# A change to a kernel

A Trainium2 kernel in raw Bass. Each change is traced through the code before it is run; then its result is given, and at the end why.

## The inputs

From the reference program:

~~~python
D_MODEL = 1024
BATCH = 1
SEQ = 512
DEPTH = 1
A_HEADS = 8
A_KV_HEADS = 2
A_HEAD_DIM = 64
IDX_HEADS = 8
IDX_DIM = 64
TOPK_MAX = 256
B_HEADS = 8
B_HEAD_DIM = 64
A_WIDTH = A_HEADS * A_HEAD_DIM
B_WIDTH = B_HEADS * B_HEAD_DIM
MIX_WIDTH = A_WIDTH + B_WIDTH
A_KV_WIDTH = A_KV_HEADS * A_HEAD_DIM
IDX_Q_WIDTH = IDX_HEADS * IDX_DIM
IN_SPLITS = (A_WIDTH, A_KV_WIDTH, A_KV_WIDTH, IDX_Q_WIDTH, IDX_DIM, IDX_HEADS,
             B_WIDTH, B_WIDTH, B_WIDTH, B_HEADS)
IN_COLS = sum(IN_SPLITS)
Q_BLOCK = 128
N_GROUPS = 4
EXPERTS_PER_GROUP = 8
N_EXPERTS = N_GROUPS * EXPERTS_PER_GROUP
TOPK_EXPERT = 2
D_FF_EXPERT = D_MODEL // 4
N_MOD = 6
EPS = 1e-6
GRID_W = 64
CTX_LEN = 256
N_ADA = 6
DIFF_HEADS = 8
DIFF_DH = 64
Q_W = 2 * DIFF_HEADS * DIFF_DH
K_W = 2 * DIFF_HEADS * DIFF_DH
V_W = DIFF_HEADS * 2 * DIFF_DH
ATTN_OUT = V_W
Q_BLK = 128
ROPE_BASE = 10000.0
SGU_CHUNK = 128
SGU_GROUPS = 8
SGU_W = 1024
SGU_GROUP_W = SGU_W // SGU_GROUPS
Z_W = 2 * SGU_W
PEER_HEADS = 8
def setup_inputs(seed=0):
    out = dict(first_inputs(seed))
    for name, value in second_inputs(seed + 1).items():
        if name != "x":
            out[name + "_2"] = value
    return out
def setup_inputs(seed=0):
    import zlib
    import numpy as np
    out = dict(_drawn_inputs(seed))
    spreads = {}
    factors = {'g_out_a': 6.637,
     'g_out_b': 6.79,
     'g_ffn': 6.056,
     'b_group': 8.0,
     'b_router': 6.998,
     'g_final': 3.298,
     'g_pre_mix_2': 6.171,
     'g_post_mix_2': 8.0,
     'g_pre_ffn_2': 2.774,
     'g_post_ffn_2': 64.0,
     'b_gate_2': 8.0,
     'lambda_q1_2': 4.559,
     'lambda_k1_2': 3.015,
     'lambda_q2_2': 8.0,
     'lambda_k2_2': 8.0,
     'subln_g_2': 50.168,
     'sgu_ln_g_2': 21.702,
     'sgu_ln_b_2': 21.769,
     'sgu_b_2': 21.757}
    for name, (base, spread) in spreads.items():
        noise = np.random.default_rng([zlib.crc32(name.encode()), seed]).standard_normal(out[name].shape)
        drawn = base * np.exp(spread * noise) if base else spread * noise
        out[name] = __import__('jax').numpy.asarray(drawn.astype(out[name].dtype))
    for name, factor in factors.items():
        out[name] = (out[name] * factor).astype(out[name].dtype)
    return out
~~~

## The kernel

This version passes the check below. Parts that the changes do not touch are left out, as marked.

~~~python
import math
from contextlib import ExitStack
import numpy as np
import concourse.bass as bass
import concourse.mybir as mybir
F32 = mybir.dt.float32
F32R = mybir.dt.float32r
U32 = mybir.dt.uint32
BF16 = mybir.dt.bfloat16
ACT = mybir.ActivationFunctionType
ALU = mybir.AluOpType
AX = mybir.AxisListType
P = 128
SEQ, D = 512, 1024
CTX = 256
KC = D // P
TT = SEQ // P
BANK = 512
SLOTS, TILE = 4, 2048
EPS, LN_EPS = 1e-6, 1e-5
HEADS, DH = 8, 64
TOPK = min(256, SEQ // 4)
GROUPS, PER_GROUP = 4, 8
EXPERTS, FF = GROUPS * PER_GROUP, D // 4
HALF = P // 2
EXTRA = 2 * SEQ // HALF
STEPS = (EXPERTS + EXTRA) // 2
DOUBLES = EXPERTS - STEPS
NO_PICK = 2 * SEQ
DIFF_HEADS = 8
KEYS = CTX + SEQ
KT = KEYS // P
LAMBDA_INIT = 0.2
SGU_GROUPS = 8
PEER_HEADS, PEER_KEYS, PEER_TOPK = 8, 128, 16
LOW_ROWS = 32
PAIRS = PEER_HEADS * PEER_TOPK
BATCHES = PEER_KEYS // 2
SPAN = 64
DENSE = SEQ - P
CHOICE_LOOPS = (0, 3, 6, 8, 10)
ROW_SLOTS, MORE_SLOTS = 3, 7
EARLY_DOTS, GATE_DOTS = 50, 104
CHANGE_DOTS = GATE_DOTS + 4
QUARTERS = 4
MASKED, FILL, TAKEN = -1e30, -1e38, -3e38
TAKEN_BELOW = -2e38
AQ, IQ, BQ, BK, AK, IK = 0, 4, 8, 12, 16, 17
FM_CHUNKS = 18
SMALL = 144
G_MIX, G_OUT, G_FFN, G_FINAL, G_PRE_MIX, G_POST_MIX, G_PRE_FFN, G_POST_FFN = range(0, 64, 8)
B_GATE, SUBLN, LAMBDA, N_VECS = 64, 80, 81, 85
N_MOD = 6 * KC
ADA_C, ADA_B1, ADA_B2, N_ADA = 0, 24, 24 + N_MOD, 24 + 2 * N_MOD
SHIFT_1, SCALE_1, GATE_1, SHIFT_2, SCALE_2, GATE_2 = range(0, N_MOD, KC)
STAGES = [("ada1", 8), ("in1", 11), ("out1", 4), ("z2", 8), ("gate2", 8), ("branch_sgu2", 4),
          ("qk2", 8), ("v2", 4), ("branch_attn2", 4), ("out2", 4), ("query", 8), ("peer", PEER_KEYS)]
FIRST = {}
N_TILES = 0
for _name, _n in STAGES:
    FIRST[_name] = N_TILES
    N_TILES += _n
COUNT = dict(STAGES)
MOD_SLOTS = 3
RSTD_BANK = 6
CUM_BANK = 0
SPANS = D // BANK
# ... lines 68 to 73 stand in the diff
    def __init__(self, sem, left):
        self.sem, self.left = sem, left
    def at(self, n):
        return self.sem, self.left + n
class Steps:
    def __init__(self, eng, sem):
        self.eng, self.sem, self.n = eng, sem, 0
    def __call__(self, ins):
        ins.then_inc(self.sem, 1)
        self.n += 1
        self.eng.wait_ge(self.sem, self.n)
def wait_tile(k, pe, n):
    pe.wait_ge(k.tile_loaded[n % SLOTS], 16 * (n // SLOTS + 1))
def slot(k, n):
    return k.ring[:, n % SLOTS, :]
def stream(k, sp, first, count):
    for n in range(first, first + count):
        sp.wait_ge(k.w_ready, split_number(n) + 1)
        sp.dma_start(slot(k, n + SLOTS), k.weights[n + SLOTS]).then_inc(k.tile_loaded[n % SLOTS], 16)
def split_number(n):
    return n - FIRST["in1"]
def parts(k, n):
    return k.w_hi[:, split_number(n) % 2], k.w_lo[:, split_number(n) % 2]
def wait_split(k, pe, n):
    pe.wait_ge(k.w_ready, split_number(n) + 1)
# ... lines 99 to 108 stand in the diff
    high_part(k, act, first + i + 1)
def low_parts(k, pool, first, count):
    for i in range(count):
        low_part(k, pool, first + i + 1)
def split_products(k, out, hi, lo, x_hi, x_lo, start, stop):
    k.nc.tensor.matmul(out, hi, x_hi, start=start, stop=False)
    k.nc.tensor.matmul(out, hi, x_lo, start=False, stop=False)
    return k.nc.tensor.matmul(out, lo, x_hi, start=False, stop=stop)
def split_stage(k, source):
    nc = k.nc
    high = k.activation_high
    turn, k.activations = k.activations, k.activations + 1
    with nc.Block(no_gpsimd_drain=True) as block:
        @block.scalar
        def _(act):
            for c in range(KC):
                nc.scalar.activation(k.h_hi[:, c], source[:, c], ACT.Copy).then_inc(high, 1)
        @block.vector
        def _(dve):
            for c in range(KC):
                dve.wait_ge(high, KC * turn + c + 1)
                nc.vector.tensor_tensor(k.h_lo[:, c], source[:, c], k.h_hi[:, c].bitcast(F32), ALU.subtract)
def stage_loads(k, count):
    earlier, k.stage_load_count = k.stage_load_count, k.stage_load_count + 16 * count
    return k.stage_loaded, earlier
def start_stage(k):
    nc = k.nc
    tile_used, cond_ready, rows_copied, turned, diagonal_ready = (
        k.sem(f"ada_{s}") for s in ("tile_used", "cond_ready", "rows_copied", "turned", "diagonal_ready"))
    squared, summed, totalled, rooted, _ = k.norm_sems
    n1 = COUNT["ada1"]
    assert n1 == 2 * SLOTS
    per_span = BANK // P
    order = (0, 2, 1, 3, 4, 6, 5, 7)
    by_tensor, by_vector = (0, 1, 4, 5), (2, 3, 6, 7)
    rows = k.ada_rows
    square, sums, acc = k.proj[:, 0:KC], k.proj[:, KC], k.proj[:, KC + 1:KC + 3]
    diagonal = k.proj[:, KC + 3].rearrange("p (t n) -> p t n", t=TT)
    root, rstd = k.proj[:, KC + 4, 0:TT], k.proj[:, KC + 5, 0:TT]
    mod_bank, sum_bank = 2, 3
    products = 4
    with nc.Block(no_gpsimd_drain=True) as block:
        @block.sync
        def _(sp):
            for n in order[:SLOTS]:
                sp.dma_start(slot(k, n), k.weights[n]).then_inc(k.tile_loaded[n], 16)
            for i, n in enumerate(order):
                if n in by_tensor:
                    sp.wait_ge(tile_used, by_tensor.index(n) + 1)
                else:
                    sp.wait_ge(k.mod_summed, products * (by_vector.index(n) + 1))
                sp.dma_start(slot(k, n), k.weights[n + SLOTS]).then_inc(k.tile_loaded[n % SLOTS], 16)
                if i == SLOTS - 1:
                    for m in range(MOD_SLOTS):
                        load_mod_tile(k, sp, m)
        @block.scalar
        def _(act):
            act.dma_start(k.ada_vecs[:], k.d["ada_vecs"]).then_inc(k.moved, 16)
            act.dma_start(k.ident[:], k.d["ident"]).then_inc(k.moved, 16)
            k.moves = 2
            act.dma_start(k.vecs[:], k.d["vecs"]).then_inc(k.loaded, 16)
            act.dma_start(k.x[:], k.d["x"]).then_inc(k.loaded, 16)
# ... lines 171 to 184 left out
        def _(pool):
            low_part(k, pool, FIRST["in1"])
        @block.tensor
        def _(pe):
            def row_part(i):
                n = by_tensor[i]
                wait_tile(k, pe, n)
                for j in range(KC // 2):
                    kc = (n % 2) * (KC // 2) + j
                    mm = nc.tensor.matmul(k.psum[0:1, i // 2], k.cond[:, kc, 0:1], slot(k, n)[:, j * BANK:(j + 1) * BANK],
                                          start=kc == 0, stop=kc == KC - 1)
                mm.then_inc(tile_used, 1)
            def turn_row(b):
                span = by_tensor[2 * b] // 2
                pe.wait_ge(rows_copied, b + 1)
                for c in range(per_span):
                    at = span * per_span + c
                    mm = nc.tensor.matmul(k.psum[:, mod_bank, at:at + 1], rows[0:1, b, c * P:(c + 1) * P], k.ident[0:1, 0:1],
                                          start=True, stop=True)
                mm.then_inc(turned, 1)
            def turn_sum(b):
                span = by_vector[2 * b] // 2
                pe.wait_ge(k.mod_summed, 2 * products * (b + 1))
                for c in range(per_span):
                    at = span * per_span + c
                    mm = nc.tensor.matmul(k.psum[:, mod_bank, at:at + 1], acc[:, b, c * P:(c + 1) * P], k.ones[:, 0:1], start=True, stop=True)
# ... lines 211 to 229 left out
        def _(dve):
            step = k.vstep
            def sum_part(i):
                n, b = by_vector[i], i // 2
                dve.wait_ge(k.tile_loaded[n % SLOTS], 16 * (n // SLOTS + 1))
                for j in range(KC // 2):
                    kc, weights = (n % 2) * (KC // 2) + j, slot(k, n)[:, j * BANK:(j + 1) * BANK]
# ... lines 237 to 264 left out
            step(nc.vector.tensor_tensor(k.mod1[:, 0:4 * per_span], k.psum[:, mod_bank, 0:4 * per_span],
# ... lines 266 to 292 left out
def mod_turn(k, pe, spans, first_unit, u, bank):
    buffers = k.mod_acc.shape[1]
    span = [i for i, vectors in enumerate(spans) for _ in vectors][u]
    pe.wait_ge(k.mod_used, 2 * (span + 1) + (0 if first_unit == 0 else EARLY_MOD_TILES))
    for m in range(BANK // P):
        at = u * (BANK // P) + m
        mm = k.nc.tensor.matmul(k.psum[:, bank, at:at + 1], k.mod_acc[:, u % buffers, m * P:(m + 1) * P], k.ones[:, 0:1],
                                start=True, stop=True)
    mm.then_inc(k.mod_turned, 1)
def chunk_products(k, pe, out, tiles, c, source, done):
    n = tiles + c // 2
    hi, lo = parts(k, n)
    wait_split(k, pe, n)
    for kc in range(KC):
        at = ((c % 2) * KC + kc) * P
        mm = split_products(k, out, hi[:, at:at + P], lo[:, at:at + P], source[0][:, kc], source[1][:, kc], kc == 0, kc == KC - 1)
    mm.then_inc(done, 1)
def row_products(k, pe, outs, tiles, tokens, done, free=None, between=None):
    for i in range(2):
        wait_split(k, pe, tiles + i)
        hi, lo = parts(k, tiles + i)
        for t, out in enumerate(outs):
            if i == 0 and free is not None:
                free(t)
            for j in range(KC // 2):
                kc, columns = i * (KC // 2) + j, slice(j * BANK, (j + 1) * BANK)
                x_hi, x_lo = tokens(t, kc)
                mm = split_products(k, out, x_hi, x_lo, hi[:, columns], lo[:, columns], kc == 0, kc == KC - 1)
            mm.then_inc(done, 1)
        if i == 0 and between is not None:
            between()
def token_parts(k, t, kc):
    return k.h_hi[:, kc, t * P:(t + 1) * P], k.h_lo[:, kc, t * P:(t + 1) * P]
def in_projection_stage(k):
    nc = k.nc
    done, copied, rows_done = (k.sem(f"in1_{s}") for s in ("done", "copied", "rows_done"))
    at_vector, at_scalar = k.forget_sems
    consts_loaded, earlier_consts = k.loaded, 32
    loaded, earlier_loads = stage_loads(k, 1)
    first = FIRST["in1"]
    n_fm = FM_CHUNKS // 2
    scaled = k.norm_sems[4]
    norm, k.norms = k.norms, k.norms + 1
    high_turn, k.activations = k.activations, k.activations + 1
    assert norm == 0 and high_turn == 0
    gain, shift = k.mod1[:, SCALE_1:SCALE_1 + KC], k.mod1[:, SHIFT_1:SHIFT_1 + KC]
    units, mod_bank = sum(len(vectors) for vectors in EARLY_SPANS), 4 + TT - 1
    with ExitStack() as scope:
        w_small = scope.enter_context(nc.sbuf_tensor("w_small", [P, KC, SMALL], F32))
        b_row = k.pick_weight[:].rearrange("p a b -> p (a b)")
        spare = k.o[:].rearrange("p t d -> p (t d)")
        tri = spare[:, 0:TILE].rearrange("p (t n) -> p t n", t=TT)
        k.head_raw = spare[:, TILE:TILE + HEADS * P].rearrange("p (h n) -> p h n", h=HEADS)
        k.slope_raw = spare[:, TILE + HEADS * P:TILE + HEADS * P + SEQ]
        log_f = spare[:, TILE + HEADS * P + SEQ:2 * TILE].rearrange("p (t n) -> p t n", t=TT)
        z, (mag, e) = k.small[:, :, 136:144], (k.squares[:, :, i] for i in range(2))
        def used(i):
            return (done, 2 * (i + 1)) if i < n_fm else (rows_done, 1 + TT * (i - n_fm + 1))
        with nc.Block(no_gpsimd_drain=True) as block:
            @block.sync
            def _(sp):
                sp.dma_start(w_small[:], k.d["w_small"]).then_inc(loaded, 16)
                n = MOD_SLOTS
                for i in range(n_fm + 2):
                    stream(k, sp, first + i, 1)
                    while n < min(EARLY_MOD_TILES, MOD_SLOTS + 3 * (i + 1)):
                        load_mod_tile(k, sp, n)
                        n += 1
                    if i == n_fm:
                        assert n == EARLY_MOD_TILES and EARLY_MOD_TILES % MOD_SLOTS == 0
                        sp.dma_start(b_row, k.d["b_forget"][0].partition_broadcast(P)).then_inc(consts_loaded, 16)
                        sp.wait_ge(k.mod_used, EARLY_MOD_TILES - MOD_SLOTS + 1)
                        sp.dma_start(tri, k.d["tri"]).then_inc(consts_loaded, 16)
                        sp.wait_ge(k.mod_used, EARLY_MOD_TILES - MOD_SLOTS + 2)
                        sp.dma_start(k.head_raw, k.d["head_rows"]).then_inc(consts_loaded, 16)
# ... lines 368 to 374 stand in the diff
                hi, lo = parts(k, first)
                for kc in range(KC):
                    pe.wait_ge(k.low_ready, kc + 1)
                    for c in range(2):
                        at = (c * KC + kc) * P
                        mm = split_products(k, k.psum[:, c], hi[:, at:at + P], lo[:, at:at + P], k.h_hi[:, kc], k.h_lo[:, kc],
                                            kc == 0, kc == KC - 1)
                        if kc == KC - 1:
                            mm.then_inc(done, 1)
                for c in range(2, FM_CHUNKS):
# ... lines 385 to 392 stand in the diff
                def sum_log_f():
                    pe.wait_ge(consts_loaded, earlier_consts + 64)
                    pe.wait_ge(copied, FM_CHUNKS)
                    pe.wait_ge(at_vector, 3)
                    for t in range(TT):
                        nc.tensor.matmul(k.psum[:, CUM_BANK], log_f[:, t], tri[:, t], start=t == 0, stop=t == TT - 1)
                pe.wait_ge(loaded, earlier_loads + 16)
                pe.wait_ge(copied, FM_CHUNKS - 2)
                pe.wait_ge(k.shifted, KC)
                for t in range(TT):
                    for kc in range(KC):
# ... lines 404 to 409 stand in the diff
            def _(act):
                for c in range(KC):
                    act.wait_ge(scaled, c + 1)
                    nc.scalar.activation(k.h_hi[:, c], k.h[:, c], ACT.Identity, bias=shift[:, c:c + 1]).then_inc(k.activation_high, 1)
                for c in range(FM_CHUNKS):
                    if c % 2 == 0:
                        next_high(k, act, first, c // 2, used)
                    if 4 <= c < 4 + KC:
                        act.wait_ge(k.low_ready, c - 3)
                        nc.scalar.activation(k.h[:, c - 4], k.h[:, c - 4], ACT.Identity, bias=shift[:, c - 4:c - 3]).then_inc(k.shifted, 1)
                    act.wait_ge(done, c + 1)
                    query = c < IQ or BQ <= c < BK
                    nc.scalar.activation(k.proj[:, c], k.psum[:, c % 4], ACT.Copy, scale=DH ** -0.5 if query else 1.0).then_inc(
                        copied, 1)
                next_high(k, act, first, n_fm, used)
                act.wait_ge(at_vector, 1)
                nc.scalar.activation(e, mag, ACT.Exp, scale=-1.0).then_inc(at_scalar, 1)
                act.wait_ge(at_scalar, 1)
                nc.scalar.activation(e, e, ACT.Ln, bias=1.0).then_inc(at_scalar, 1)
                next_high(k, act, first, n_fm + 1, used)
            @block.vector
            def _(dve):
                def make_low(c):
                    dve.wait_ge(k.activation_high, c + 1)
                    nc.vector.scalar_tensor_tensor(k.h_lo[:, c], k.h[:, c], shift[:, c:c + 1], k.h_hi[:, c].bitcast(F32), ALU.add,
                                                   ALU.subtract).then_inc(k.low_ready, 1)
                for c in range(KC):
                    nc.vector.scalar_tensor_tensor(k.h[:, c], k.x[:, c], gain[:, c:c + 1], k.psum[:, RSTD_BANK], ALU.mult, ALU.mult).then_inc(
                        scaled, 1)
                    if c >= 1:
# ... lines 440 to 446 stand in the diff
                                        k.ada_vecs[:, ADA_B1 + at:ADA_B1 + at + single], ALU.add).then_inc(k.vstep.sem, 1)
                per = BANK // P
                both = k.psum[:, mod_bank, single:single + 4 * KC].rearrange("p (s v m) -> p v s m", v=2, m=per)
                for v in range(2):
                    nc.vector.tensor_tensor(k.mod2[:, v, 0:2 * KC].rearrange("p (s m) -> p s m", m=per), both[:, v],
                                            k.ada_vecs[:, ADA_B2:ADA_B2 + 2 * KC].rearrange("p (s m) -> p s m", m=per),
                                            ALU.add).then_inc(k.vstep.sem, 1)
                k.vstep.n += 3
                dve.wait_ge(k.vstep.sem, k.vstep.n)
                dve.sem_inc(k.mod_read, 1)
                fold(k, k.mod1[:, SCALE_2:SCALE_2 + KC], G_FFN, 1.0)
                fold(k, k.mod2[:, 0, SCALE_1:SCALE_1 + KC], G_PRE_MIX, 1.0)
                fold(k, k.mod2[:, 1, SCALE_1:SCALE_1 + KC], G_PRE_MIX, 1.0)
                k.vstep(nc.vector.memset(log_f, 0.0))
                dve.wait_ge(consts_loaded, earlier_consts + 64)
                dve.wait_ge(rows_done, 1)
                for i in range(2):
                    k.vstep(nc.vector.tensor_copy(k.small[:, 2 * i:2 * i + 2], k.psum[:, 2 + i, 0:2 * SMALL].rearrange(
                        "p (t n) -> p t n", t=2)))
                k.vstep(nc.vector.tensor_tensor(z, z, b_row.unsqueeze(1).broadcast_to([P, TT, HEADS]), ALU.add))
                nc.vector.scalar_tensor_tensor(mag, z, -1.0, z, ALU.mult, ALU.max).then_inc(at_vector, 1)
                dve.wait_ge(at_scalar, 2)
                for row in (0, LOW_ROWS):
                    nc.vector.scalar_tensor_tensor(log_f[:, :, row:row + HEADS], z, 0.0, e, ALU.min, ALU.subtract).then_inc(at_vector, 1)
                for t in range(TT):
                    dve.wait_ge(rows_done, 1 + TT + t + 1)
                    nc.vector.tensor_copy(k.v_b[:, t], k.psum[:, 4 + t])
def head_half(chunk_view, half):
    return chunk_view[half * DH:(half + 1) * DH]
def attention_stage(k):
    nc = k.nc
    square_done, scored, maxed, exped, turned, turned_copied, weighed, out_copied, masks_ready = (
        k.sem(f"attn_{s}") for s in ("square_done", "scored", "maxed", "exped", "turned", "turned_copied", "weighed", "out_copied",
                                     "masks_ready"))
    pair_high, pair_low = k.pair_sems
    index_done, relued, added = (k.sem(f"index_{s}") for s in ("done", "relued", "added"))
    at_vector, at_scalar = k.forget_sems
    loaded, earlier_loads = stage_loads(k, 1)
    index_pairs = HEADS // 2
    per_pair = TT - 1
    index_units = [(q, i) for q in range(index_pairs) for i in range(1, TT)]
    pairs = [(a, g) for a in (1, 0) for g in range(HEADS // 2)]
    units = [(p, i) for p in range(len(pairs)) for i in range(TT)]
    n = len(units)
    first_sparse = n // 2
    choices = TOPK // 8 * 2
    per_unit = choices // first_sparse
    assert choices == per_unit * first_sparse
    DEEP = 3
    def heads(p):
        a, g = pairs[p]
        return (g, g + HEADS // 2) if a == 0 else (2 * g, 2 * g + 1)
    def sources(q):
        if q < index_pairs:
            return (k.proj[:, IQ + q], slice(0, SEQ)), (k.proj[:, IK], slice(SEQ, 2 * SEQ))
        a, g = pairs[q - index_pairs]
        query, key = (AQ + g, AK) if a == 0 else (BQ + g, BK + g)
        return (k.proj[:, query], slice(0, SEQ)), (k.proj[:, key], slice(SEQ, 2 * SEQ))
    with ExitStack() as scope:
        def sb(name, shape, kind=F32):
            return scope.enter_context(nc.sbuf_tensor(name, shape, kind))
        spare, used = k.h[:].rearrange("p c n -> p (c n)"), [0]
# ... lines 509 to 516 left out
        pairs_hi, pairs_lo = (sb(f"attn_pairs_{part}", [P, 2, 2 * SEQ], F32R) for part in ("hi", "lo"))
# ... lines 518 to 520 left out
        with nc.Block(no_gpsimd_drain=True) as block:
# ... lines 522 to 525 left out
            def _(pe):
                def index_score(v):
# ... lines 528 to 535 left out
                    hi, lo = pairs_hi[:, q % 2], pairs_lo[:, q % 2]
                    for step, (stationary, moving) in enumerate(((hi, hi), (hi, lo), (lo, hi))):
# ... lines 538 to 541 left out
                def score(u):
                    p, i = units[u]
# ... lines 544 to 552 left out
                    hi, lo = pairs_hi[:, (index_pairs + p) % 2], pairs_lo[:, (index_pairs + p) % 2]
                    for step, (stationary, moving) in enumerate(((hi, hi), (hi, lo), (lo, hi))):
# ... lines 555 to 572 left out
                def turn(u):
                    i = units[u][1]
# ... lines 575 to 582 left out
                def weigh(u):
                    p, i = units[u]
# ... lines 585 to 604 left out
            def _(dve):
                def maxima(u):
                    w = P * (units[u][1] + 1)
# ... lines 608 to 610 left out
                def normalise(u):
                    p, i = units[u]
# ... lines 613 to 654 left out
                nc.vector.scalar_tensor_tensor(low, k.psum[LOW_ROWS:LOW_ROWS + HEADS, CUM_BANK], -1.0, low.bitcast(F32), ALU.mult,
                                               ALU.subtract).then_inc(at_vector, 1)
# ... lines 657 to 669 left out
                        mark_chosen()
                    if t < n:
                        maxima(t)
                    if t < first_sparse:
                        for c in range(per_unit):
                            choose(per_unit * t + c)
                    if t > DEEP:
                        normalise(t - DEEP - 1)
            @block.gpsimd
            def _(pool):
                for q in range(index_pairs + len(pairs)):
                    for s, (source, at_columns) in enumerate(sources(q)):
                        pool.wait_ge(pair_high, 2 * q + s + 1)
                        nc.gpsimd.tensor_tensor(pairs_lo[:, q % 2, at_columns], source, pairs_hi[:, q % 2, at_columns].bitcast(F32),
                                                ALU.subtract).then_inc(pair_low, 1)
            @block.scalar
            def _(act):
                def split(q):
                    if 2 <= q < index_pairs + 2:
                        act.wait_ge(index_done, per_pair * (q - 1))
                    if q >= index_pairs + 2:
                        act.wait_ge(scored, TT * (q - index_pairs - 1))
                    for source, at_columns in sources(q):
                        nc.scalar.activation(pairs_hi[:, q % 2, at_columns], source, ACT.Copy).then_inc(pair_high, 1)
                def relu(v):
                    w = P * (index_units[v][1] + 1)
                    act.wait_ge(index_done, v + 1)
                    if v >= 2:
                        act.wait_ge(added, 2 * (v - 1))
                    nc.scalar.activation(probs[:, v % 2, :, 0:w], k.psum[:, index_bank(v):index_bank(v) + 2, 0:w], ACT.Relu).then_inc(relued, 1)
                def exp(u):
                    w = P * (units[u][1] + 1)
                    act.wait_ge(maxed, u + 1)
                    if u == 0:
                        act.wait_ge(added, 2 * len(index_units))
                    if u >= DEEP:
                        act.wait_ge(turned, u - DEEP + 1)
                    for j in range(2):
                        v = 2 * u + j
                        nc.scalar.activation(probs[:, u % DEEP, j, 0:w], k.psum[:, 2 * (u % 2) + j, 0:w], ACT.Exp, bias=neg_max[:, v:v + 1],
                                             accum_out=total[:, v:v + 1]).then_inc(exped, 1)
                def copy_turned(u):
                    w = P * (units[u][1] + 1)
                    act.wait_ge(turned, u + 1)
                    if u >= 2:
                        act.wait_ge(weighed, u - 1)
                    nc.scalar.activation(probs_t[:, u % 2, :, 0:w], k.psum[:, 4:6, 0:w], ACT.Copy).then_inc(turned_copied, 1)
                def square(u):
                    p, i = units[u]
                    a = pairs[p][0]
                    act.wait_ge(out_copied, u + 1)
                    if u >= 2:
                        act.wait_ge(square_done, 2 * (u - 1))
                    for j, h in enumerate(heads(p)):
                        at = a * HEADS * DH + h * DH
                        nc.scalar.activation(squared[:, u % 2, j], k.o[:, i, at:at + DH], ACT.Square,
                                             accum_out=k.squares[:, i, a, h:h + 1]).then_inc(square_done, 1)
                split(0)
                nc.scalar.activation(k.neg_cum[:], k.psum[:, CUM_BANK], ACT.Copy, scale=-1.0).then_inc(at_scalar, 1)
                split(1)
                for v, (q, i) in enumerate(index_units):
                    relu(v)
# ... lines 732 to 744 stand in the diff
        Again(sem, n) for sem in (scored, maxed, turned, turned_copied, weighed, out_copied)]
def head_norm_stage(k, name, groups, gain, squares, gain_scale=1.0):
    nc = k.nc
    std_ready, scaled, turned, copied, rooted = k.head_norm_sems
    turn, k.head_norms = k.head_norms, k.head_norms + 1
    high = k.activation_high
    high_turn, k.activations = k.activations, k.activations + 1
    width = D // groups
    with ExitStack() as scope:
        total = scope.enter_context(nc.sbuf_tensor(f"{name}_total", [P, TT, groups], F32))
        rstd = scope.enter_context(nc.sbuf_tensor(f"{name}_rstd", [P, TT, groups], F32))
        gains = scope.enter_context(nc.sbuf_tensor(f"{name}_gains", [P, KC], F32))
        with nc.Block(no_gpsimd_drain=True) as block:
            @block.vector
            def _(dve):
                step = k.vstep
                step(nc.vector.tensor_scalar(gains[:], gain, gain_scale, None, ALU.mult))
                if squares.shape[-1] > 1:
                    step(nc.vector.tensor_reduce(total[:], squares, AX.X, ALU.add))
                else:
                    step(nc.vector.tensor_copy(total[:], squares.rearrange("p t g n -> p t (g n)")))
                nc.vector.tensor_scalar(total[:], total[:], 1.0 / width, EPS, ALU.mult, ALU.add).then_inc(std_ready, 1)
                dve.wait_ge(rooted, turn + 1)
                step(nc.vector.reciprocal(rstd[:], total[:]))
                for t in range(TT):
                    rows = k.o[:, t].rearrange("p (g n) -> p g n", g=groups)
                    nc.vector.tensor_tensor(rows, rows, rstd[:, t].unsqueeze(2).broadcast_to([P, groups, width]),
                                            ALU.mult).then_inc(scaled, 1)
                for c in range(KC):
                    dve.wait_ge(high, KC * high_turn + c + 1)
                    nc.vector.scalar_tensor_tensor(k.h_lo[:, c], k.psum[:, c % 4], gains[:, c:c + 1], k.h_hi[:, c].bitcast(F32), ALU.mult,
                                                   ALU.subtract).then_inc(copied, 1)
            @block.tensor
            def _(pe):
                pe.wait_ge(scaled, TT * turn + TT)
                for c in range(KC):
                    if c >= 4:
                        pe.wait_ge(copied, KC * turn + c - 3)
                    for t in range(TT):
                        mm = nc.tensor.transpose(k.psum[:, c % 4, t * P:(t + 1) * P], k.o[:, t, c * P:(c + 1) * P], k.ident[:])
                    mm.then_inc(turned, 1)
            @block.scalar
            def _(act):
                act.wait_ge(std_ready, turn + 1)
                nc.scalar.activation(total[:], total[:], ACT.Sqrt).then_inc(rooted, 1)
                for c in range(KC):
                    act.wait_ge(turned, KC * turn + c + 1)
                    nc.scalar.activation(k.h_hi[:, c], k.psum[:, c % 4], ACT.Copy, scale=gains[:, c:c + 1]).then_inc(high, 1)
def out_projection_stage(k):
    nc = k.nc
    done, added, squared, summed, biased, scaled = (k.sem(f"out1_{n}") for n in ("done", "added", "squared", "summed", "biased", "scaled"))
    consts, earlier_consts = stage_loads(k, 6)
    first = FIRST["out1"]
    n = GROUPS + EXPERTS
    def used(i):
        return (done, 2 * (i + 1))
    with ExitStack() as scope:
        def sb(name, shape):
            return scope.enter_context(nc.sbuf_tensor(name, shape, F32))
        w_route, w_scaled, b_route = sb("w_route", [P, KC, n]), sb("w_route_scaled", [P, KC, n]), sb("b_route", [P, n])
        spare = k.o[:].rearrange("p t d -> p (t d)")
        shift_rows, square = spare[:, 0:D].rearrange("p (c n) -> p c n", c=KC), spare[:, D:2 * D].rearrange("p (r n) -> p r n", r=2)
        sums, before = spare[:, 2 * D:2 * D + SEQ], spare[:, 3 * D:3 * D + P]
        with nc.Block(no_gpsimd_drain=True) as block:
# ... lines 809 to 820 left out
            def _(pool):
                low_parts(k, pool, first, COUNT["out1"])
# ... lines 823 to 882 left out
def first_of_largest(k, sb, name, values, n, prio):
# ... lines 884 to 888 left out
    step(nc.vector.tensor_tensor(less[:], values, top[:].unsqueeze(2).broadcast_to(shape), ALU.subtract))
# ... lines 890 to 906 left out
def route_stage(k):
# ... lines 908 to 917 left out
    with ExitStack() as scope:
# ... lines 919 to 934 left out
        with nc.Block(no_gpsimd_drain=True) as block:
# ... lines 936 to 943 left out
            def _(dve):
# ... lines 945 to 968 left out
                nc.vector.tensor_tensor(delta[:], top2[:], top1[:], ALU.subtract).then_inc(at_vector, 1)
# ... lines 970 to 986 left out
                step(nc.vector.tensor_tensor(base[:], total, sums[0][:, PAD:], ALU.subtract))
                step(nc.vector.scalar_tensor_tensor(base[:], base[:], float(E - 1), k.iota_row[:, 0:E], ALU.add, ALU.subtract))
# ... lines 989 to 1260 left out
def qk_stage(k):
# ... lines 1262 to 1264 left out
    first = FIRST["qk2"]
    n = 2 * KC
    units, mod_bank, first_unit = len(LATE_SPANS), 6, sum(len(vectors) for vectors in EARLY_SPANS)
    mod_tiles = 2 * units
# ... lines 1269 to 1271 left out
    with ExitStack() as scope:
# ... lines 1273 to 1277 left out
        with nc.Block(no_gpsimd_drain=True) as block:
# ... lines 1279 to 1291 left out
            def _(pool):
                for i in range(KC):
                    low_part(k, pool, first + i + 1)
                    if 1 <= i <= 2:
                        for c in range((i - 1) * KC // 2, i * KC // 2):
                            pool.wait_ge(ctx_high, c + 1)
                            nc.gpsimd.tensor_tensor(k.ctx_lo[:, c], k.h_ctx[:, c], k.ctx_hi[:, c].bitcast(F32), ALU.subtract).then_inc(
                                ctx_low, 1)
            @block.tensor
            def _(pe):
# ... lines 1302 to 1308 left out
                for c in range(n):
# ... lines 1310 to 1321 left out
                    if c >= 2:
                        for u in range(summed(c - 3) // 2, summed(c - 2) // 2):
                            mod_turn(k, pe, LATE_SPANS, first_unit, u, mod_bank)
# ... lines 1325 to 1345 left out
            def _(dve):
# ... lines 1347 to 1357 left out
                dve.wait_ge(k.mod_turned, first_unit + units)
                k.vstep(nc.vector.tensor_tensor(k.mod2[:, 0, GATE_1:N_MOD], k.psum[:, mod_bank, 0:4 * KC],
# ... lines 1360 to 1363 left out
def values_stage(k):
    nc = k.nc
    done, copied = k.sem("v2_done"), k.sem("v2_copied")
    first = FIRST["v2"]
    def used(i):
        return (done, KT * (i + 1))
    with nc.Block(no_gpsimd_drain=True) as block:
# ... lines 1371 to 1374 left out
        def _(pool):
            low_parts(k, pool, first, 4)
# ... lines 1377 to 1396 left out
def combine_projection_stage(k):
# ... lines 1398 to 1402 left out
    first = FIRST["z2"]
# ... lines 1404 to 1412 left out
    with ExitStack() as scope:
# ... lines 1414 to 1420 left out
        with nc.Block(no_gpsimd_drain=True) as block:
# ... lines 1422 to 1430 left out
            def _(pool):
                low_parts(k, pool, first, 8)
            @block.tensor
            def _(pe):
# ... lines 1435 to 1461 left out
                hi, lo = parts(k, first)
                for kc in range(KC):
                    pe.wait_ge(low, kc + 1)
                    for c in range(2):
                        at = (c * KC + kc) * P
                        mm = split_products(k, k.psum[:, z_banks[c]], hi[:, at:at + P], lo[:, at:at + P], k.h_hi[:, kc], k.h_lo[:, kc],
# ... lines 1468 to 1482 left out
            def _(dve):
# ... lines 1484 to 1512 left out
                def make_low(c):
                    dve.wait_ge(high, c + 1)
                    nc.vector.scalar_tensor_tensor(k.h_lo[:, c], z[:, c], shift[:, c:c + 1], k.h_hi[:, c].bitcast(F32), ALU.add,
                                                   ALU.subtract).then_inc(low, 1)
# ... lines 1517 to 1562 left out
def sgu_gates_stage(k, early):
# ... lines 1564 to 1570 left out
    first = FIRST["gate2"]
# ... lines 1572 to 1589 left out
    with nc.Block(no_gpsimd_drain=True) as block:
# ... lines 1591 to 1608 left out
        def _(pool):
            low_parts(k, pool, first, ALL // 2)
# ... lines 1611 to 1673 left out
        def _(dve):
# ... lines 1675 to 1683 left out
            for t in range(TT):
                step(nc.vector.tensor_scalar(vz[:, t], vz[:, t], moments[:, t, 0:1], std[:, t:t + 1], ALU.subtract, ALU.mult))
# ... lines 1686 to 1695 left out
            for g in range(SGU_GROUPS):
                dve.wait_ge(*u_high.at(g + 1))
                nc.vector.tensor_tensor(u_lo[:, g], k.u[:, g], u_hi[:, g].bitcast(F32), ALU.subtract).then_inc(u_low.sem, 1)
# ... lines 1699 to 1720 left out
def diff_attention_stage(k):
# ... lines 1722 to 1727 left out
    units = [(i, h) for h in range(DIFF_HEADS) for i in range(TT)]
# ... lines 1729 to 1732 left out
    n = len(units)
    DEEP = 3
    HALF_KEYS = KEYS // 2
    with ExitStack() as scope:
# ... lines 1737 to 1742 left out
        with nc.Block(no_gpsimd_drain=True) as block:
            @block.tensor
            def _(pe):
                def score(u, j):
                    i, h = units[u]
# ... lines 1748 to 1751 left out
                    hi, lo = (head_half(part[:, h % 2], j) for part in (pairs_hi, pairs_lo))
                    queries = slice(KEYS + i * P, KEYS + (i + 1) * P)
                    split_products(k, k.psum[:, 2 * j, :], hi[:, queries], lo[:, queries], hi[:, 0:BANK], lo[:, 0:BANK], True, True)
                    split_products(k, k.psum[:, 2 * j + 1, 0:KEYS - BANK], hi[:, queries], lo[:, queries], hi[:, BANK:KEYS],
                                   lo[:, BANK:KEYS], True, True).then_inc(scored, 1)
# ... lines 1757 to 1765 left out
                def weigh(u):
                    h = units[u][1]
# ... lines 1768 to 1786 left out
            def _(dve):
# ... lines 1788 to 1801 left out
                def copy_out(u):
                    i, h = units[u]
# ... lines 1804 to 1809 left out
                step(nc.vector.tensor_tensor(neg_lam[:], lam_exp[:, 1:2], lam_exp[:, 0:1], ALU.subtract))
                step(nc.vector.tensor_scalar(neg_lam[:], neg_lam[:], LAMBDA_INIT, None, ALU.subtract))
# ... lines 1812 to 1819 left out
            def _(pool):
                for h in range(DIFF_HEADS):
                    for s, (source, at_columns) in enumerate(sources(h)):
                        pool.wait_ge(pair_high, earlier_parts + 2 * h + s + 1)
                        nc.gpsimd.tensor_tensor(pairs_lo[:, h % 2, at_columns], source, pairs_hi[:, h % 2, at_columns].bitcast(F32),
                                                ALU.subtract).then_inc(pair_low, 1)
            @block.scalar
            def _(act):
# ... lines 1828 to 1841 left out
                def copy_turned(u):
                    for half in range(2):
                        act.wait_ge(turned, 2 * u + half + 1)
                        if u >= 2:
                            act.wait_ge(weighed, u - 1)
                        nc.scalar.activation(probs_t[:, u % 2, half * HALF_KEYS:(half + 1) * HALF_KEYS],
                                             k.psum[:, 4 + half, 0:HALF_KEYS], ACT.Copy).then_inc(turned_copied, 1)
# ... lines 1849 to 1852 left out
                def square(u):
                    i, h = units[u]
# ... lines 1855 to 1859 left out
                for t in range(n + DEEP + 2):
                    if t < n:
                        exp(t)
                        i, h = units[t]
                        if i == 1 and 1 <= h < DIFF_HEADS - 1:
                            split(h + 1)
                    if 2 <= t < n + 2:
                        copy_turned(t - 2)
                    if t > DEEP + 1:
                        square(t - DEEP - 2)
def mix_query_stage(k, mix, tail, choice):
# ... lines 1871 to 1879 left out
    first, first_out, first_query = FIRST["branch_attn2"], FIRST["out2"], FIRST["query"]
# ... lines 1881 to 1910 left out
    with nc.Block(no_gpsimd_drain=True) as block:
# ... lines 1912 to 1920 left out
        def _(pool):
            low_parts(k, pool, first, KC + 8)
        @block.tensor
        def _(pe):
# ... lines 1925 to 1934 left out
            for c in range(KC):
                if c >= 4:
                    pe.wait_ge(*y_copied.at(c - 3))
                hi, lo = parts(k, first_out + c // 2)
                wait_split(k, pe, first_out + c // 2)
                for kc in range(KC):
# ... lines 1941 to 1943 left out
                    mm = split_products(k, k.psum[:, 4 + c % 4], hi[:, at:at + P], lo[:, at:at + P], hi_parts[:, kc], lo_parts[:, kc],
# ... lines 1945 to 1953 left out
            hi, lo = parts(k, first_query)
            wait_split(k, pe, first_query)
            for kc in range(KC):
                pe.wait_ge(*input_low.at(kc + 1))
                for c in range(2):
                    at = (c * KC + kc) * P
                    mm = split_products(k, k.psum[:, 2 + c], hi[:, at:at + P], lo[:, at:at + P], hi_parts[:, kc], lo_parts[:, kc],
# ... lines 1961 to 1982 left out
        def _(dve):
            dve.wait_ge(k.moved, 16 * earlier_moves)
            for c in range(KC):
# ... lines 1986 to 1990 left out
                nc.vector.tensor_tensor(lo_parts[:, c], k.u[:, c], hi_parts[:, c].bitcast(F32), ALU.subtract).then_inc(mixed_low.sem, 1)
# ... lines 1992 to 2011 left out
            def low(c):
                dve.wait_ge(*input_high.at(c + 1))
                nc.vector.scalar_tensor_tensor(lo_parts[:, c], y[:, c], shift[:, c:c + 1], hi_parts[:, c].bitcast(F32), ALU.add,
                                               ALU.subtract).then_inc(input_low.sem, 1)
# ... lines 2016 to 2070 left out
def split_high(k, act, m, r):
    n = FIRST["peer"] + r
    act.wait_ge(k.tile_loaded[n % SLOTS], (m - r) * (16 // SLOTS) + 16 * (n // SLOTS + 1))
    k.nc.scalar.activation(parts(k, n)[0], slot(k, n), ACT.Copy).then_inc(k.w_high, 1)
def split_low(k, eng, m):
    n = FIRST["peer"] + m
    hi, lo = parts(k, n)
    eng.wait_ge(k.w_high, split_number(n) + 1)
    eng.tensor_tensor(lo, slot(k, n), hi.bitcast(F32), ALU.subtract).then_inc(k.w_ready, 1)
# ... lines 2080 to 2116 left out
def wait_parts(k, eng, m):
    eng.wait_ge(k.w_ready, m + (split_number(FIRST["peer"]) + 1))
def refill(k, sp, m, r):
# ... lines 2120 to 2122 left out
    sp.dma_start(slot(k, n), source).then_inc(k.tile_loaded[n % SLOTS], 16)
# ... lines 2124 to 2150 left out
def peer_choice_stage(k):
# ... lines 2152 to 2157 left out
    H, K = PEER_HEADS, PEER_TOPK
    with ExitStack() as scope:
# ... lines 2160 to 2162 left out
        top, index_u, index = sb("sub_top", [P, 2 * H, K]), sb("sub_index_u", [P, 2 * H, K], U32), sb("sub_index", [P, 2 * H, K])
# ... lines 2164 to 2169 left out
        with nc.Block(no_gpsimd_drain=True) as block:
# ... lines 2171 to 2190 left out
            def _(dve):
# ... lines 2192 to 2229 left out
                for t in range(TT):
                    best_of(t, [k.scores[:, t, c] for c in range(2 * H)], lambda j: top[:, j], lambda j: index_u[:, j])
                    step(nc.vector.tensor_copy(index[:], index_u[:]))
# ... lines 2233 to 2244 left out
                    for s, at in ((0, place_a), (1, place_b)):
# ... lines 2246 to 2250 left out
                        lists = index[:].rearrange("p (h s) n -> p h s n", s=2)
# ... lines 2252 to 2257 left out
                    nc.vector.tensor_tensor(expo[:], best[:], best[:, :, 0:1].broadcast_to([P, H, K]), ALU.subtract).then_inc(ready, 1)
# ... lines 2259 to 2318 left out
def peer_tail_stage(k, tail):
# ... lines 2320 to 2383 left out
    def each_step(eng, step, peeled=0):
        for b in range(peeled):
            step(b, b)
        with eng.Fori(peeled // SLOTS, loops) as g:
# ... lines 2388 to 2391 left out
    with nc.Block(no_gpsimd_drain=True) as block:
# ... lines 2393 to 2447 left out
        def _(dve):
# ... lines 2449 to 2462 left out
            def low(b, r):
                dve.wait_ge(a_high, b + 1)
                nc.vector.tensor_tensor(a_lo[:, r % 2].rearrange(flat), hid[:, r % 2], a_hi[:, r % 2].rearrange(flat).bitcast(F32),
                                        ALU.subtract).then_inc(a_ready, 1)
# ... lines 2467 to 2646 left out
def build(nc, d):
    with ExitStack() as whole:
# ... lines 2649 to 2674 left out
        k.w_high, k.w_ready = k.sem("tile_high"), k.sem("tile_split")
# ... lines 2676 to 2685 left out
        with ExitStack() as main:
            (k.x,) = place(main, x=[P, KC, SEQ])
            k.ada_vecs, k.cond = place(main, ada_vecs=[P, N_ADA], cond=[P, KC, 3])
            with ExitStack() as scope:
                k.o, k.squares = place(scope, o=[P, TT, D], squares=[P, TT, 2, HEADS])
                with ExitStack() as attention:
                    k.proj, k.v_b, k.small = place(attention, proj=[P, FM_CHUNKS, SEQ], v_b=[P, TT, HEADS * DH], small=[P, TT, SMALL])
# ... lines 2693 to 2774 left out
def pack_weights(i):
# ... lines 2776 to 2783 left out
    put("in1", FM_CHUNKS // 2, token_major(bv))
# ... lines 2785 to 2875 left out
~~~

## The check

Each version is built for the chip and then run in the instruction-level simulator with its race detector on. The run must end, and the outputs must be finite and agree with the reference within bounds. A version can fail by a data race, a semaphore race, a deadlock, NaN or inf, wrong values, a read of memory that it has not written, or a refusal by the build. The simulator fills memory that was never written with NaN and refuses most reads of bytes that still belong to an earlier tile. The race detector takes semaphore waits and drains, with what follows from them, as order. Queue order serves between TensorE's matmuls and transposes, except in the row-tile case below; on another engine it does not order a compute instruction's write after an earlier compute instruction's read, whatever the distance. It also counts as data races, when nothing orders them, two engines on one PSUM bank and 32-partition quadrant, reads included; two matmuls from different row tiles of one tiling mode into one bank and quadrant; and two Pool instructions in which different Q7 cores both read or both write the same 16 partitions, the cores being counted from each operand's start partition. A wait on an engine's compute instruction covers its earlier compute instructions. Most reads of SBUF or PSUM bytes last written under another tensor's name are refused, padding included.

## Change 1, to the kernel above

~~~diff
--- before.py
+++ after.py
@@ -68,6 +68,8 @@
 EARLY_SPANS = [(0,)] * (4 * SPANS) + [(1, 2)] * (2 * SPANS)
 LATE_SPANS = [(1,)] * (4 * SPANS)
 EARLY_MOD_TILES = 2 * len(EARLY_SPANS)
+SUMMED_FIRST = (0, 4, 7, 11, 14, 17, 19, 21, 22, 24)
+TURN_AFTER = (2, 3, 4, 5, 6, 7, 8, 10, 12, 13, 14, 15, 16, 17)
 class Core:
     pass
 class Again:
@@ -99,10 +101,10 @@
 def high_part(k, act, n):
     wait_tile(k, act, n)
     k.nc.scalar.activation(parts(k, n)[0], slot(k, n), ACT.Copy).then_inc(k.w_high, 1)
-def low_part(k, pool, n):
+def low_part(k, eng, n):
     hi, lo = parts(k, n)
-    pool.wait_ge(k.w_high, split_number(n) + 1)
-    k.nc.gpsimd.tensor_tensor(lo, slot(k, n), hi.bitcast(F32), ALU.subtract).then_inc(k.w_ready, 1)
+    eng.wait_ge(k.w_high, split_number(n) + 1)
+    eng.tensor_tensor(lo, slot(k, n), hi.bitcast(F32), ALU.subtract).then_inc(k.w_ready, 1)
 def next_high(k, act, first, i, used):
     if i > 0:
         act.wait_ge(*used(i - 1))
@@ -368,7 +370,7 @@
                         sp.dma_start(k.slope_raw, k.d["slope_pos"]).then_inc(consts_loaded, 16)
             @block.gpsimd
             def _(pool):
-                low_parts(k, pool, first, n_fm + 2)
+                low_part(k, pool, first + n_fm + 2)
             @block.tensor
             def _(pe):
                 wait_split(k, pe, first)
@@ -385,8 +387,8 @@
                     if c >= 4:
                         pe.wait_ge(copied, c - 3)
                     chunk_products(k, pe, k.psum[:, c % 4], first, c, (k.h_hi, k.h_lo), done)
-                    if c >= FM_CHUNKS - units:
-                        mod_turn(k, pe, EARLY_SPANS, 0, c - (FM_CHUNKS - units), mod_bank)
+                    if c in TURN_AFTER:
+                        mod_turn(k, pe, EARLY_SPANS, 0, TURN_AFTER.index(c), mod_bank)
                 def free(t):
                     if 4 + t == mod_bank:
                         pe.wait_ge(k.mod_read, 1)
@@ -404,6 +406,8 @@
                         mm = nc.tensor.matmul(k.psum[:, 2 + t // 2, (t % 2) * SMALL:(t % 2 + 1) * SMALL],
                                               k.h[:, kc, t * P:(t + 1) * P], w_small[:, kc], start=kc == 0, stop=kc == KC - 1)
                 mm.then_inc(rows_done, 1)
+                for u in range(len(TURN_AFTER), units):
+                    mod_turn(k, pe, EARLY_SPANS, 0, u, mod_bank)
                 row_products(k, pe, [k.psum[:, 4 + t] for t in range(TT)], first + n_fm, lambda t, kc: token_parts(k, t, kc), rows_done, free,
                              sum_log_f)
             @block.scalar
@@ -440,7 +444,12 @@
                         make_low(c - 1)
                 make_low(KC - 1)
                 for i in range(EARLY_MOD_TILES):
+                    if i == 0:
+                        dve.wait_ge(k.w_ready, 1)
+                    if i in SUMMED_FIRST:
+                        low_part(k, nc.vector, first + 1 + SUMMED_FIRST.index(i))
                     mod_sum(k, dve, EARLY_SPANS, 0, 0, i)
+                low_part(k, nc.vector, first + len(SUMMED_FIRST))
                 dve.wait_ge(k.mod_turned, units)
                 at, single = GATE_1, 4 * KC
                 nc.vector.tensor_tensor(k.mod1[:, at:at + single], k.psum[:, mod_bank, 0:single],
@@ -732,13 +741,13 @@
                     if i == 1 and q >= 1:
                         split(q + 1)
                 for t in range(n + DEEP + 2):
+                    if 2 <= t < n + 2:
+                        copy_turned(t - 2)
                     if t < n:
                         exp(t)
                         p, i = units[t]
                         if i == 1 and p < len(pairs) - 1:
                             split(index_pairs + p + 1)
-                    if 2 <= t < n + 2:
-                        copy_turned(t - 2)
                     if t > DEEP + 1:
                         square(t - DEEP - 2)
     k.again = [Again(square_done, 2 * n), Again(exped, 2 * n)] + [
~~~

### Trace

1. Hunks in order.
- H1: constants `SUMMED_FIRST` (10 entries) and `TURN_AFTER` (14 entries).
- H2: `low_part` issues on the engine passed in; touches `w_high`, `w_ready`, `w_hi`, `w_lo`, `ring`.
- H3: Pool in `in_projection_stage` does only `low_part(k, pool, first + n_fm + 2)`.
- H4: `mod_turn` units 0..13 run after chunks in `TURN_AFTER`; PSUM bank 7, `mod_used`, `mod_turned`, `mod_acc`.
- H5: units 14.. run after the small matmuls, before `row_products`.
- H6: DVE gains a wait on `w_ready` 1 and `low_part` calls inside and after the `mod_sum` loop.
- H7: in attention, ACT issues `copy_turned(t - 2)` before `exp(t)`.

2. Numbers. `SPANS` = 2, so `EARLY_SPANS` has 8 + 4 = 12 entries and `EARLY_MOD_TILES` = 24. `units` = 8·1 + 4·2 = 16. `n_fm` = 9, `first` = 8, `mod_bank` = 4 + 4 − 1 = 7. H5 runs units 14 and 15, so all 16 turns still happen and `dve.wait_ge(k.mod_turned, units)` can be met.

3. H2, callers. Other stages pass `pool` as `eng`. `split_low(k, eng, m)` already calls `eng.tensor_tensor`, and the Pool handle now issues it. On DVE both inputs, `slot(k, n)` and `hi.bitcast(F32)`, are SBUF from partition 0, the output is F32R `w_lo`; the same form as `make_low` writing `h_lo`. `nc.vector` carries `wait_ge` as an engine handle. Both inputs start in quadrant 0, so the two-quadrant hang case does not arise.

4. H3/H6, which splits get a low part. Before, Pool did `first + 1 .. first + 11`, that is splits 1..11, eleven increments of `w_ready` on top of the one from `start_stage` (split 0). Now Pool does split 11 only. On DVE, `i` runs over `range(24)` = 0..23. `SUMMED_FIRST` values 0, 4, 7, 11, 14, 17, 19, 21, 22 are hit, giving splits 1..9. The value 24 is never hit. Is split 10 lost? After the loop, `low_part(k, nc.vector, first + len(SUMMED_FIRST))` = `first + 10` supplies it. Total: 9 + 1 + 1 = 11, as before; later stages' counts stay aligned.

5. `w_ready` now has two producers in this stage. Can the Pool increment for split 11 stand in for the DVE increment for split 10, so that a wait for 11 is met wrongly? Pool waits `w_high` ≥ 12. That increment comes from `next_high(k, act, first, n_fm + 1, used)`, i = 10, which first waits `used(9)` = `(rows_done, 1 + 4·1)` = 5. The fifth `rows_done` follows the i = 0 half of `row_products`, after `wait_split(first + 9)`, `w_ready` ≥ 10; this alone orders split 9, not split 10.

6. Following the rest of that half. `free(t)` for t = 3 has `4 + t == mod_bank`, so PE waits `mod_read` ≥ 1 before the matmuls that give `rows_done` 5. DVE does `dve.sem_inc(k.mod_read, 1)` after `dve.wait_ge(k.vstep.sem, k.vstep.n)` on three adds issued after the split-10 `low_part`. A wait on an engine's compute instruction covers its earlier compute instructions, so split 10's increment (value 11) is ordered before `mod_read`, before `rows_done` 5, before high 11, before Pool's increment (value 12). Waiters for 11 (PE tile `first + 10`, SP stream i = 10) can only be met by split 10.

7. Start of the chain. Could DVE's split 1 reach `w_ready` 1 before Pool's split 0? `dve.wait_ge(k.w_ready, 1)` at i = 0 precedes the first DVE `low_part`, so value 1 is Pool's alone.

8. Write-after-read on `w_lo`. Split s writes `w_lo[:, s % 2]`, last read by PE for tile s − 2. DVE waits `w_high` ≥ s + 1; high s is issued by `next_high` with i = s − 1 after `used(s − 2)`: for s = 2, `done` ≥ 2; for s = 10, `used(8)` = `done` ≥ 18. The PE reads are complete. The ring slot is reloaded only after `stream` sees `w_ready` ≥ s + 1, and its load is covered through ACT's `wait_tile`.

9. Deadlock between DVE lows and PE turns. High s needs chunk 2s − 3 done and ACT past the copy of 2s − 3; turns come after their chunk's `done`. Turn u waits `mod_used` ≥ 2(span + 1), meaning tiles up to 2·span + 1 summed. PE chunks 2s, 2s+1 need low s. Low s sits before `mod_sum` i: s1@0, s2@4, s3@7, s4@11, s5@14, s6@17, s7@19, s8@21, s9@22, s10@end.
- Low 2 needs chunk 1; sums 0..3 before it.
- Turn 0 (after c = 2, needs low 1): tiles 0, 1. Turn 1 (c = 3): tiles ≤ 3, all before low 2.
- Turn 2 (c = 4): tile 5, after low 2, before low 3. Turn 3 (c = 5): tile 7, behind low 3, which needs chunk 3, done.
- Turn 4 (c = 6): tile 9. Turn 5 (c = 7): tile 11, behind low 4 needing chunk 5. Turn 6 (c = 8): tile 13. Turn 7 (c = 10): tile 15, behind low 5 needing chunk 7.
- Turns 8, 9 (c = 12, 13): span 8, tile 17, behind low 6 needing chunk 9. Turns 10, 11 (c = 14, 15): tile 19, behind low 7 needing chunk 11. Turns 12, 13 (c = 16, 17): tile 21, behind low 8 needing chunk 13. Turns 14, 15: tile 23, behind low 9 needing chunk 15.
Each sum a turn needs lies behind a low whose chunk is already finished.

10. The reverse direction: `mod_sum` must wait for a turn to free a `mod_acc` buffer, and `mod_sum`, `load_mod_tile` and the buffer count are left out. Low s must precede chunk 2s, so sums before it may need only turns before chunk 2s. Low 2: sums 0..3 (units 0, 1), turns 0, 1 available. Low 4: sums ≤ 10 (unit 5), turns ≤ 5. Low 6: sum 16 (units 8, 9), turns ≤ 7. Low 7: sum 18 (units 10, 11), turns ≤ 9. Low 8: sum 20 (units 12, 13), turns ≤ 11. Low 10: sum 23 (units 14, 15), turns ≤ 13 before the small matmuls. With reuse distance two units or more, each need is met.

11. SP feeding of mod tiles. After stream i (waits low i) tiles up to `3 + 3(i + 1)` − 1 load. Low 2 needs tile 3 (after stream 0). Low 3: tile 6 (stream 1). Low 4: tile 10 (stream 2, up to 11). Low 5: tile 13 (stream 3). Low 6: 16 (stream 4). Low 7: 18 (stream 5). Tiles to 23 come after stream 6, needing low 6 only. No cycle.

12. H5 and bank 7. Turns 14, 15 precede `row_products`; DVE reads bank 7 after `mod_turned` 16, and PE overwrites bank 7 only after `mod_read`. Low 10 needs high 10, issued after `done` 18, ahead of ACT's `at_vector` wait; DVE reaches `mod_read` without needing `rows_done`.

13. H7. `copy_turned(t − 2)` waits `turned` ≥ t − 1 and `weighed` ≥ t − 3; turn t − 2 needs `exp(t − 2)`, issued two trips earlier. It reads banks 4:6 and writes `probs_t`; `exp` uses banks 0..3 and `probs`, disjoint. `exp(t)` keeps its own `turned` wait. The PE order lies in left-out lines; PE must score t − 1 and t without waiting on `exp(t)`, and ACT now does strictly earlier the work PE's weigh depends on.

14. Weighing. No fault follows from the printed lines. The riskiest new access is Pool's split-11 increment of `w_ready` beside DVE's split 10, closed by `pe.wait_ge(k.mod_read, 1)` in `free(3)` ahead of `rows_done` 5. The remaining doubt is the unseen `mod_sum` and attention PE order. The version is expected to pass.

Verdict before the run: it passes the check (chance of passing: 80 in 100).

### Result

The version passed the check. It also gave the right result on a Trainium2 chip.

## Why change 1 passed

A near version failed with a semaphore race:

~~~text
SemaphoreRace: DVE (I-1157) increments semaphore 126:tile_split from 1 to 2 and is not ordered after SP (I-257)'s wait for it >= 1, which can be met by Pool (I-103) (incremented it to 1) and also by this update: on hardware the wait may pass after either.
~~~

From that version to this one:

~~~diff
--- before.py
+++ after.py
@@ -445,4 +445,6 @@
                 make_low(KC - 1)
                 for i in range(EARLY_MOD_TILES):
+                    if i == 0:
+                        dve.wait_ge(k.w_ready, 1)
                     if i in SUMMED_FIRST:
                         low_part(k, nc.vector, first + 1 + SUMMED_FIRST.index(i))
~~~

The weak spot is `k.w_ready` (`tile_split`), which now has two producers, Pool and DVE. The rule comes from the message: a wait that one increment meets is refused when another increment could also meet it and is ordered neither after that wait nor after the first increment.

In the near version the first DVE `low_part(k, nc.vector, first + 1 + ...)` waited only `w_high` ≥ 2. Nothing ordered it after Pool's split 0, `low_part(k, pool, FIRST["in1"])` in `start_stage`. I-103 is likely that Pool increment, I-1157 the DVE one, and I-257 the `sp.wait_ge(k.w_ready, split_number(n) + 1)` of `stream` at i = 0, value 1. Met by DVE first, SP would reload the ring slot that Pool is still reading, and `wait_split(k, pe, first)` could pass before `w_lo[:, 0]` is written (not run). The line `dve.wait_ge(k.w_ready, 1)` puts Pool's increment first. Before the change Pool issued every increment of `start_stage` and `in_projection_stage`, one producer in sequence.

At the other end, Pool's split 11 waits `w_high` ≥ 12, behind `rows_done` ≥ 5. That lies behind `pe.wait_ge(k.mod_read, 1)` in `free(3)`, which follows DVE's split 10. No run shows that link removed.

The trace in hindsight. Step 7 decided it: "`dve.wait_ge(k.w_ready, 1)` at i = 0 precedes the first DVE `low_part`", the line whose absence the near version's run punishes. Step 14 ranked split 11 as riskiest instead; steps 5 and 6 close that one correctly.

Step 11 is false at "Tiles to 23 come after stream 6, needing low 6 only": with `MOD_SLOTS` = 3 their loads must also wait for mod slots to be freed by earlier sums, presumably in the left-out `load_mod_tile`.

Steps 10, 11 and 13 rested on left-out lines (`mod_sum`, the `mod_acc` buffer count, the attention PE order). Step 3 assumed `nc.vector` has `wait_ge`. The pass settles those doubts: no deadlock, no refusal.

To carry over. When increments of a counted semaphore move from one engine to another, check both hand-over points: the new engine's first increment must be ordered after the old engine's last one before it, and the old engine's next one after the new engine's last, or in either case after every wait that the later increment could otherwise help to meet in place of the earlier one.
